# A change to a kernel

A Trainium2 kernel in raw Bass. Each change is traced through the code before it is run; then its result is given, and at the end why.

## The inputs

From the reference program:

~~~python
D_MODEL = 1024
BATCH = 1
SEQ = 1024
DEPTH = 2
DEC_BATCH = 8
DEC_SEQ = 1
PAST_LEN = 4096
PAGE_SIZE = 128
N_EVEN = (DEPTH + 1) // 2
N_ODD = DEPTH // 2
N_MOD = 6
EPS = 1e-6
NEG = -1e30
CONV_CH = D_MODEL // 2
CONV_W = 3
HG_WIDTH = D_MODEL // 2
HG_DK = 128
HG_HEADS = HG_WIDTH // HG_DK
HG_CHUNK = 64
EVEN_SPLITS = (CONV_CH, 2 * CONV_CH, 3 * CONV_CH, 3 * CONV_CH + HG_WIDTH,
               3 * CONV_CH + 2 * HG_WIDTH, 3 * CONV_CH + 3 * HG_WIDTH)
EVEN_IN = 3 * CONV_CH + 4 * HG_WIDTH
EVEN_OUT = CONV_CH + HG_WIDTH
MLA_HEADS = 8
NOPE = 128
ROPE_D = 64
V_D = 128
Q_LORA = 384
KV_LORA = 256
ROPE_THETA = 10000.0
MLA_SCALE = (NOPE + ROPE_D) ** -0.5
Q_BLOCK = 128
D_FF = ((8 * D_MODEL // 3 + 255) // 256) * 256
kernel_name = 'hybrid_conv_hgrn2_mla_adaln_decode_step'
F32 = jnp.float32
~~~

The reference program's inputs, by name, type and shape:

~~~text
x_prompt: float32 [1, 1024, 1024]
x_sample: float32 [8, 1, 1024]
c_prompt: float32 [1, 1024]
c_sample: float32 [8, 1024]
cache_conv: float32 [1, 8, 2, 512]
state_hgrn: float32 [1, 8, 4, 128, 128]
cache_ckv: float32 [1, 320, 128, 256]
cache_krope: float32 [1, 320, 128, 64]
page_table: int32 [8, 32]
w_ada: float32 [2, 1024, 6144]
b_ada: float32 [2, 6144]
norm_mix: float32 [2, 1024]
norm_ffn: float32 [2, 1024]
w_in_even: float32 [1, 1024, 3584]
conv_w: float32 [1, 3, 512]
hg_lb_logits: float32 [1, 512]
hg_gnorm: float32 [1, 128]
w_out_even: float32 [1, 1024, 1024]
w_dqkv: float32 [1, 1024, 704]
q_norm: float32 [1, 384]
w_uq: float32 [1, 384, 1536]
kv_norm: float32 [1, 256]
w_uk: float32 [1, 256, 8, 128]
w_uv: float32 [1, 256, 8, 128]
w_o: float32 [1, 1024, 1024]
w_gu: float32 [2, 1024, 5632]
w_down: float32 [2, 2816, 1024]
norm_final: float32 [1024]
~~~

## The kernel

This version passes the check below. Parts that the changes do not touch are left out, as marked.

~~~python
from contextlib import ExitStack
import concourse.bass as bass
import numpy as np
from concourse import mybir
F = mybir.dt.float32
R = mybir.dt.float32r
I32 = mybir.dt.int32
ACT = mybir.ActivationFunctionType
ALU = mybir.AluOpType
AX = mybir.AxisListType
RMAX = bass.bass_isa.ReduceOp.max
P = 128
D = 1024
KT = D // P
T = 1024
NS = 8
N = T + NS
# ... lines 18 to 20 left out
TB = T // P
EPS = 1e-6
CG = 4
GC = P // CG
NEG = -1e30
HEADS = 4
CH = 64
# ... lines 28 to 35 left out
ROPE = 64
HR = ROPE // 2
CT = 2
QT = 3
MLA_SCALE = (P + ROPE) ** -0.5
# ... lines 41 to 45 left out
PIECES = [(d, h * NBL // 2, NBL // 2) for d in range(4) for h in range(2)] + [(d, 0, NBL) for d in range(4, BL)]
AW = 256
ADA_SHIFT_SCALE = 2 * KT // 2
ADA_MIX = 3 * KT // 2
ADA_LAYER = 6 * KT // 2
EARLY_BANKS = (4, 5, 0, 1)
# ... lines 52 to 74 left out
HI_MIX, HI_OUT, HI_FFN0, HI_LAT, HI_CQ, HI_CKV, HI_FFN1 = (NC * n for n in (0, KT, 2 * KT, 3 * KT, 4 * KT, 4 * KT + QT, 4 * KT + QT + CT))
# ... lines 76 to 97 left out
def unit(u):
    d, small = divmod(u, 2)
    return (d % 2, d // 2, True) if small else (d % 2, TB - 1 - d // 2, False)
class InOrder:
# ... lines 102 to 114 left out
    def enter_from(self, i, per, first):
        self.start, self.per = self.base + self.n, per
        self.base, self.n = i * per + (self.start - first * per), 0
# ... lines 118 to 124 left out
def trunk(nc, x_prompt, x_sample, c_prompt, c_sample, cache_conv, state_hgrn, cache_ckv, cache_krope,
# ... lines 126 to 130 left out
    with ctx:
# ... lines 132 to 135 left out
        xT = sb("xT", [P, KT, N])
# ... lines 137 to 142 left out
        ident = sb("ident", [P, P])
# ... lines 144 to 150 left out
        siluc = sb("siluc", [P, KT, 1 + NS])
# ... lines 152 to 162 left out
        used = {}
        def lay(stage, name, shape, dt=F):
            at = used.get(stage, 0)
            used[stage] = at + int(np.prod(shape[1:])) * 4 + 31 & ~31
            assert used[stage] <= ARENA, (name, used[stage], ARENA)
            return nc.alloc_sbuf_tensor_at(name, shape, dt, offset=at0 + at)
        b_adaT = vec0[:, 0:96].rearrange("p (l i) -> p l i", l=2)
        gT = vec0[:, 96:128].rearrange("p (s l k) -> p s l k", s=2, l=2)
        finT = vec1[:, 0:8]
        convT = vec1[:, 8:20].rearrange("p (w j) -> p w j", w=3)
        gnT = vec1[:, 20:21]
        qnT = vec1[:, 21:24]
        kvnT = vec1[:, 24:26]
        cT = vec1[:, 26:98].rearrange("p (n k) -> p n k", k=KT)
        xtok = lay("set", "xtok", [P, TB, D])
        xstok = lay("set", "xstok", [NS, D])
        sqtok = lay("set", "sqtok", [P, D])
        adare = lay("set", "adare", [P, 4, AW])
        rtok = lay("set", "rtok", [P, TB + 1])
        drt = lay("roots", "drt", [P, TB + 1, P])
        rows0 = lay("set", "rows0", [P, P])
        rows1 = lay("set", "rows1", [98, P])
        rows2 = lay("set", "rows2", [64, P])
        hf = lay("mix", "hf", [P, N])
        hk = lay("mix", "hk", [P, N])
        hq = lay("mix", "hq", [P, N])
        hv = lay("mix", "hv", [P, N])
        ug = lay("mix", "ug", [P, N + 2])
# ... lines 191 to 209 left out
        sil = [lay("ffn", f"sil{c}", [P, CW]) for c in range(NC)]
        NH = 6
        used["high"] = 4 * most * N * 2 - NH * CW * 4
        htmp = [lay("high", f"htmp{b}", [P, CW]) for b in range(NH)]
        atmp = [lay("ffn", f"atmp{c}", [P, CW]) for c in range(NC)]
        used["norm"] = used["ffn"]
        adaw = [lay("norm", f"adaw{b}", [P, KT, AW]) for b in range(2)]
        adar = lay("norm", "adar", [P, AW])
        us = lay("norm", "us", [P, KT, NS])
        used["early"], used["late"] = used["high"], 70912
        used["late0"] = used["late"]
        acc_early = [lay("early", f"acce{c}", [P, CW]) for c in range(NC)]
        acc_late = [lay("late", f"accl{c}", [P, CW]) for c in range(NC)]
        kr = lay("keep", "kr", [P, N])
        rc = lay("keep", "rc", [P, N])
        rsn = lay("keep", "rsn", [P, N])
        sw = [lay("keep", f"sw{c}", [P, CW]) for c in range(NC)]
        os32 = lay("keep", "os32", [P, MH, NS])
# ... lines 228 to 248 left out
        used["lat"] = used["pair"] = used["tail"] = used["keep"]
        qn = lay("lat", "qn", [P, 2, N])
        used["ckv"] = used["lat"]
        acc_ckv = [lay("ckv", f"acck{c}", [P, CW]) for c in range(NC)]
        qr = lay("lat", "qr", [P, N])
        used["pair"] = used["lat"]
        ckv32 = lay("lat", "ckv32", [P, CT, N])
        wukw = lay("lat", "wukw", [P, CT, MH * P])
        used["kv"] = used["lat"]
        used["lat"] = max(used["lat"], 4 * most * N * 2)
# ... lines 259 to 268 left out
        assert used["pair"] <= used["kv"]
        kn = lay("kv", "kn", [P, 2, N])
        vv = lay("kv", "vv", [P, TB, 2 * P])
        used["tok"] = used["kv"]
        quarter("kv", 3)
        assert used["kv"] <= used["late0"]
# ... lines 275 to 292 left out
        adae = [nc.alloc_sbuf_tensor_at(f"adae{i}", [P, KT, 2 * AW], F, offset=w_at - (2 - i // 2) * KT * N * 4 + i % 2 * 2 * KT * AW * 4)
                for i in range(ADA_SHIFT_SCALE // 2)]
        UQ = MH * (P + ROPE)
        wuqw = [free_h[:, 0:UQ], free_h[:, UQ:2 * UQ], free_l[:, 0:UQ]]
        used["own"] = 0
        wow = [lay("own", f"wow{w}", [P, MH, AW]) for w in range(2)]
        used["own"] = max(used["own"], used["keep"])
        wow += [lay("own", f"wow{w}", [P, MH, AW]) for w in range(2, 4)]
        assert used["own"] <= used["high"] - NH * CW * 4
        used["tail"] = used["kv"] - 2 * 5120 - 8192 - 8256
        wuvw = lay("tail", "wuvw", [P, CT, MH * P])
        own = lay("tail", "own", [P, D])
        ytok = [lay("fin", f"ytok{b}", [P, D]) for b in range(2)]
# ... lines 306 to 308 left out
        w34 = ctx.enter_context(nc.psum_tensor("bank34", [P, 1024], F))
        w56 = ctx.enter_context(nc.psum_tensor("bank56", [P, 1024], F))
        b7 = ctx.enter_context(nc.psum_tensor("bank7", [P, 512], F))
        bank = [t[:] for t in low] + [w[:, 512 * j:512 * j + 512] for w in (w34, w56) for j in range(2)] + [b7[:]]
        sbank = [w34, w56]
        vecs_loaded, ident_ready = map(sem, ("vecs_loaded", "ident_ready"))
        x_loaded = [sem(f"x_loaded{i}") for i in range(2)]
        ssq_ready, rtok_ready = map(sem, ("ssq_ready", "rtok_ready"))
        vec_bank, vec_ready, xt_bank, xt_dve = map(sem, ("vec_bank", "vec_ready", "xt_bank", "xt_dve"))
        ada_part = sem("ada_part")
        siluc_ready, ada_used, ada_copied, ada_back, ada_bank, mod_ready = map(
            sem, ("siluc_ready", "ada_used", "ada_copied", "ada_back", "ada_bank", "mod_ready"))
# ... lines 321 to 328 left out
        hi_ready, lo_ready = sem("hi_ready"), sem("lo_ready")
# ... lines 330 to 371 left out
        def _(sp):
            def load(g, b, dst, src):
                sp.wait_ge(w_split, g + 1)
                sp.sem_inc(turns, 1)
                sp.dma_start(dst, src).then_inc(w_loaded[b], 32)
            def load_ada(l, a, b):
                sp.wait_ge(ada_used, a + ADA_LAYER * l + 1)
# ... lines 379 to 392 stand in the diff
            def head_weights(s):
                load(G_IN + s, s % 2, wst[s % 2][:], win[:, :, Z_ORDER[s % 7], s // 7, :])
            def mixer():
                for h in range(HEADS):
                    for u in range(7):
                        if h > 0 or u > 1:
                            head_weights(7 * h + u)
                        if h == 0 and u == 3:
                            for a in range(ADA_SHIFT_SCALE + 2, ADA_MIX):
# ... lines 402 to 407 left out
            def out_proj():
# ... lines 409 to 411 left out
                for p, (k0, k1_) in enumerate(X_PARTS):
                    sp.wait_ge(lo_ready, HI_OUT + ROWS0 * (NC - 1) + k1_ if k1_ < KT else HI_FFN0)
                    sp.dma_start(xT[:, k0:k1_, :], x_rest[:, k0:k1_, :]).then_inc(x_back[p], 16)
# ... lines 415 to 449 left out
            def pair_weights(r, first, end):
# ... lines 451 to 455 left out
                for u in range(first, end):
# ... lines 457 to 459 left out
                    elif u == 2:
# ... lines 461 to 465 left out
                    elif u < 5:
                        load(g + u, b, wst[b][:, 0:CT, :], wk[:, :, bass.ds(r, 1), u - 3, :].rearrange("p k o m -> p k (o m)"))
                    elif u == 5:
# ... lines 469 to 482 left out
            def tokens_out(first, end):
                for i in range(first, end):
                    b = i % 4
                    rows = P if i < TB else NS
# ... lines 487 to 489 left out
                    sp.dma_start(dst_c, ctok[b][0:rows, 0:CT * P]).then_inc(tk_saved[b], 16)
                    sp.dma_start(dst_r, ctok[b][0:rows, CT * P:PW]).then_inc(tk_saved[b], 16)
# ... lines 492 to 521 left out
            def final():
                sp.wait_ge(conv_out, 1)
                for dst, r0, n in ((conv_prompt.rearrange("o b w (j p) -> (o b w j) p", p=P), 0, 8),
                                   (conv_sample.rearrange("o n w (j p) -> (o n w j) p", p=P), 8, 64)):
                    sp.dma_start(dst, crow[r0:r0 + n, :]).then_inc(saved, 16)
                for i in range(TB + 1):
                    b = i % 2
                    sp.wait_ge(yt_out[b], 2 * (i // 2) + 2)
                    dst = y_prompt[0, i * P:(i + 1) * P, :] if i < TB else y_sample.rearrange("n o d -> (n o) d")
                    sp.dma_start(dst, ytok[b][0:P if i < TB else NS, :]).then_inc(yt_saved[b], 16)
# ... lines 532 to 537 left out
            for b in range(2):
                sp.sem_inc(ada_loaded[b], 16 * ADA_SHIFT_SCALE // 2)
# ... lines 540 to 550 left out
        def _(pool):
# ... lines 552 to 576 left out
            def model_lows(hi0):
                for c in range(NC):
                    w = CW if c < NC - 1 else LASTP
                    for k in range(KT):
                        pool.wait_ge(hi_ready, hi0 + KT * c + k + 1)
# ... lines 582 to 612 left out
            def ffn(l, g0, hi0, after):
                model_lows(hi0)
                g = g0
                for f0, n in FFN_CHUNKS:
# ... lines 617 to 628 left out
                    if f0 + n == FT:
                        split_and_add(g, after)
# ... lines 631 to 699 left out
        def _(act):
            def high(dst, src, ready=hi_ready):
                nc.scalar.copy(dst, src).then_inc(ready, 1)
            def square(inst, k, c, src):
                if k == 0:
                    dst = acc_of[inst][c]
                else:
# ... lines 707 to 709 left out
                    dst = sq[j % 2]
                w = src.shape[-1]
                nc.scalar.activation(dst[:, 0:w], src, ACT.Square).then_inc(sq_ready, 1)
            def model_squares(inst, ready):
                for k in range(KT):
                    for c in range(NC):
                        ready(k, c)
                        square(inst, k, c, xT[:, k, cols(c)])
            def root(inst, c, scale):
                act.wait_ge(ss_ready, NC * inst + c + 1)
# ... lines 720 to 729 stand in the diff
                    nc.scalar.activation(h[:, 0:w], h[:, 0:w], ACT.Identity, bias=shift).then_inc(hi_ready, 1)
            def sample_highs(inst):
                act.wait_ge(us_ready, SAMPLE_NORM[inst] + 1)
                nc.scalar.copy(hh[:, :, T:N], us[:]).then_inc(ush_ready, 1)
            def model_norm(inst, ht0, which):
                root(inst, 0, 1.0 / D)
                late = inst == 5
                for c in range(NC):
                    if c + 1 < NC and not (late and c == 1):
                        root(inst, c + 1, 1.0 / D)
                    model_highs(ht0, which, c)
                    if late and c == 1:
                        root(inst, c + 1, 1.0 / D)
                sample_highs(inst)
            def ada_rows(a, b):
                act.wait_ge(ada_used, a + 1 + 2)
                act.wait_ge(ada_back, a + 1)
                nc.scalar.copy(adar[:], bank[4 + b][:, 0:AW]).then_inc(ada_copied, 1)
            def updated(g):
                return lambda k, c: act.wait_ge(bank_free[c], g + k + 2)
            def setup():
                for dst, src in ((rows1[26:34, :], c_prompt.rearrange("o (i p) -> (o i) p", p=P)),
                                 (rows1[34:98, :], c_sample.rearrange("n (i p) -> (n i) p", p=P)),
                                 (rows0[0:96, :], b_ada.rearrange("l (i p) -> (l i) p", p=P)),
                                 (rows0[96:112, :], norm_mix.rearrange("l (i p) -> (l i) p", p=P)),
                                 (rows0[112:128, :], norm_ffn.rearrange("l (i p) -> (l i) p", p=P)),
                                 (rows1[0:8, :], norm_final.rearrange("(i p) -> i p", p=P)),
                                 (rows1[8:20, :], conv_w.rearrange("o w (j p) -> (o w j) p", p=P)),
                                 (rows1[20:21, :], hg_gnorm),
                                 (rows1[21:24, :], q_norm.rearrange("o (i p) -> (o i) p", p=P)),
                                 (rows1[24:26, :], kv_norm.rearrange("o (i p) -> (o i) p", p=P)),
# ... lines 761 to 787 stand in the diff
                nc.scalar.activation(hk[:, cols(c)], bank[c][:, 0:CW], ACT.Sigmoid, scale=-1.0).then_inc(bank_free[c], 1)
            def split_high(g):
                b = g % 2
                act.wait_ge(w_loaded[b], 32 * (g // 2 + 1))
                act.wait_ge(bank_ready[NC - 1], g + 1)
                nc.scalar.copy(whi[b][:], wst[b][:]).then_inc(w_hi, 1)
            def head_norm(h):
                act.wait_ge(oacc_ready, h + 1)
                for c in range(NC):
                    nc.scalar.activation(hsq[c], oacc[:, cols(c)], ACT.Square).then_inc(hsq_ready, 1)
                def root_of(c, src):
                    nc.scalar.activation(hsq[c], src[:, 0:CW], ACT.Sqrt, bias=EPS, scale=1.0 / P).then_inc(hrt_ready, 1)
# ... lines 800 to 808 left out
            def mixer():
                for h in range(HEADS):
# ... lines 811 to 813 left out
                    def tokens(task, dst):
                        act.wait_ge(wk_ready, WK * h + task + 1)
                        nc.scalar.copy(dst, bank[5].rearrange("p (b k) -> p b k", b=4)).then_inc(wk_free, 1)
# ... lines 817 to 826 left out
                    if h == 0:
                        ada_rows(ADA_SHIFT_SCALE, 0)
                        ada_rows(ADA_SHIFT_SCALE + 1, 1)
                    for c in range(NC):
                        filled(SLOT_V, c)
                        nc.scalar.copy(hv[:, cols(c)], bank[c][:, 0:CW]).then_inc(bank_free[c], 1)
                        if h == 0 and c < 2:
                            ada_rows(ADA_SHIFT_SCALE + 2 + c, c)
# ... lines 835 to 846 left out
                    for c in range(NC):
                        filled(SLOT_G, c)
                        nc.scalar.activation(xT[:, h + HEADS, cols(c)], bank[c][:, 0:CW], ACT.Sigmoid).then_inc(gsig_ready, 1)
# ... lines 850 to 857 left out
            def first_rows(c):
# ... lines 859 to 861 left out
                for k in range(ROWS0):
                    high(hh[:, k, cols(c)], xT[:, k, cols(c)])
            def out_proj():
                head_norm(HEADS - 1)
                for c in range(NC):
                    act.wait_ge(y_ready, NC * (HEADS - 1) + c + 1)
                    high(hh[:, ROWS0, cols(c)], xT[:, ROWS0, cols(c)])
                ready = updated(G_OUT)
                for m in range(KT):
# ... lines 871 to 873 left out
                    for c in range(NC):
                        ready(m, c)
                        square(1, m, c, xT[:, m, cols(c)])
            def ffn(l, g0, inst, ht0):
                if l == 0:
                    act.wait_ge(mod_ready, 3)
                model_norm(inst, ht0, 2 * l + 1)
                g = g0
                for f0, n in FFN_CHUNKS:
                    act.wait_ge(bank_ready[NC - 1], g + READY0[NC - 1])
                    with_ada = l == 0 and f0 < ADA_LAYER // 2
                    with nc.scalar.Fori(0, n) as i:
                        m0 = i * 3 + 3 * (FT * l + f0)
                        for c in range(NC):
                            act.wait_ge(bank_ready[c], 2 * i + g + 1 + READY0[c])
                            act.wait_ge(act_ready, m0 + c + 1)
                            nc.scalar.activation(sil[c][:], bank[c][:, 0:CW], ACT.Silu).then_inc(bank_free[c], 1)
# ... lines 891 to 894 left out
                        for c in range(NC):
                            act.wait_ge(act_ready, m0 + c + 1 + NC)
                            high(one(ahi[:, bass.ds(i, 1), cols(c)]), atmp[c][:], ahi_ready)
                    g += 2 * n + KT
                model_squares(2 if l == 0 else 6, updated(g - KT))
            def swap_halves(dst, src, n, done):
# ... lines 901 to 903 left out
            def latents():
                act.wait_ge(mod_ready, 4)
# ... lines 906 to 924 left out
            def projections(r, between=lambda step: None):
                g = r * PAIR_SLOTS + G_PAIR
                def out_of(u, c, dst):
                    act.wait_ge(bank_ready[c], g + u + 1 + READY0[c])
                    nc.scalar.copy(dst, bank[c][:, 0:CW]).then_inc(bank_free[c], 1)
# ... lines 930 to 943 left out
            def attention(r):
# ... lines 945 to 954 left out
                def page_probs(d):
# ... lines 956 to 961 left out
                    nc.scalar.activation(pd[:, 0:w], bank[6][:, 0:w], ACT.Exp, bias=negm[:, d:d + 1], scale=MLA_SCALE,
                                         accum_out=part_sum[:, d:d + 1]).then_inc(dp_ready, 1)
                def probs(u):
# ... lines 965 to 968 left out
                    src = bank[1] if small else w34
                    nc.scalar.activation(pp[u % 2][:, 0:w], src[:, 0:w], ACT.Exp, bias=amx[u % 2][:, 1:2],
                                         scale=MLA_SCALE, accum_out=amx[u % 2][:, 2:3]).then_inc(p_ready, 1)
# ... lines 972 to 978 left out
                def output(u):
                    e, q, small = unit(u)
                    act.wait_ge(ao_ready, u0 + u + 1 + 2)
                    high(hh[:, O0 + e, q * P:(q + 1) * P], bank[0][:, 0:P], oh_ready)
# ... lines 983 to 1003 left out
            def pairs():
                def between(step):
                    if step[0] == "query":
                        e, c = step[1:]
                        if e == 0:
                            root(4, c, 1.0 / (CT * P))
                        else:
                            act.wait_ge(kr_ready, NC)
                            for k in range(CT):
                                act.wait_ge(ht_ready, 81 + CT * c + k + 1)
                                high(hh[:, QT + k, cols(c)], ckv32[:, k, cols(c)])
                    elif step[0] == "rotated":
                        act.wait_ge(kr_ready, NC)
                        nc.scalar.copy(kr[ROPE:P, :], kr[0:ROPE, :]).then_inc(kr2_ready, 1)
                        act.wait_ge(qs_ready, 1)
                        swap_halves(qsw[:], bank[6][0:ROPE, 0:MH * NS].rearrange("p (h n) -> p h n", h=MH), 2, qs_sw)
                    else:
                        e, c = step[1:]
                        tokens(3 * e + c)
                        if e == 1 and c == NC - 1:
                            for i in range(6, TB + 1):
                                tokens(i)
                def tokens(i):
                    b, rows = i % 4, P if i < TB else NS
                    act.wait_ge(tk_ready, i + 1)
                    act.wait_ge(tk_saved[b], 32 * (i // 4) + 32)
                    nc.scalar.copy(ctok[b][0:rows, :], bank[3 + i % 2][0:rows, 0:PW]).then_inc(tk_taken, 1)
                projections(0, between)
# ... lines 1032 to 1039 left out
                for w in range(4):
                    act.dma_start(wow[w][:], w_o[0].rearrange("(h p) (w m) -> p w h m", p=P, m=AW)[:, w]).then_inc(wow_loaded, 16)
                ready = updated(G_FFN1 - KT)
                for k in range(KT):
                    for c in range(NC):
                        ready(k, c)
                        square(5, k, c, xT[:, k, c * CW:c * CW + (CW if c < NC - 1 else LASTP)])
                    if k == 2:
                        weights_of(r)
            def final():
                for c in range(NC):
                    root(6, c, 1.0 / D)
                act.wait_ge(conv_bank, 1)
                nc.scalar.copy(crow[:], bank[0][0:72, 0:P]).then_inc(conv_out, 1)
                for i in range(TB + 1):
                    b, rows = i % 2, P if i < TB else NS
                    act.wait_ge(yt_bank[1], i + 1)
                    act.wait_ge(yt_saved[b], 16 * (i // 2) + 16)
                    nc.scalar.copy(ytok[b][0:rows, 512:D], bank[4 + 2 * b][0:rows, :]).then_inc(yt_out[b], 1)
# ... lines 1059 to 1072 left out
        def _(dve):
# ... lines 1074 to 1078 left out
            def column_roots(inst, c):
                rs_c = bank[SS_BANKS[inst][c]][:, 0:CW]
                if inst == 0:
                    dve.wait_ge(ss_ready, c + 1)
                    return rs_c
                dve.wait_ge(rt_ready, NC * inst + c + 1)
# ... lines 1085 to 1091 stand in the diff
                    rs_c = column_roots(inst, c)
                    w = CW if c < NC - 1 else LASTP
                    for k in range(KT):
                        m = KT * c + k
                        if m >= NH:
# ... lines 1097 to 1102 stand in the diff
                order(v.tensor_tensor(us[:], us[:], a[:, :, 1:1 + NS], ALU.mult))
                v.tensor_tensor(us[:], us[:], shift[:, :, 1:1 + NS], ALU.add).then_inc(us_ready, 1)
                dve.wait_ge(ush_ready, SAMPLE_NORM[inst] + 1)
                v.tensor_tensor(hl[:, :, T:N], us[:], hh[:, :, T:N].bitcast(F), ALU.subtract).then_inc(ls_ready, 1)
            def add_to_x(c, m, gate, src, turn, order=order):
                w = CW if c < NC - 1 else LASTP
                if c == NC - 1:
                    order(v.tensor_tensor(gtmp[:], src[:, w:CW], one(gate[:, bass.ds(m, 1), 1:1 + NS]), ALU.mult))
                xc = one(xT[:, bass.ds(m, 1), c * CW:c * CW + w])
                ins = v.scalar_tensor_tensor(xc, src[:, 0:w], one(gate[:, bass.ds(m, 1), 0:1]), xc, ALU.mult, ALU.add)
                if c == NC - 1:
                    order.put(ins)
                    xs = one(xT[:, bass.ds(m, 1), T:N])
# ... lines 1116 to 1120 left out
            def modulation(group, l, first, end, norms):
                dve.wait_ge(ada_bank, group + 1)
                order(v.tensor_tensor(mod[:, l, first:end], bank[6][:, first * 9:end * 9].rearrange("p (i n) -> p i n", n=9),
                                      b_adaT[:, l, first:end].unsqueeze(2).to_broadcast([P, end - first, 9]), ALU.add))
                for s in norms:
                    order(v.scalar_tensor_tensor(amp[:, 2 * l + s], mod[:, l, 24 * s + KT:24 * s + 2 * KT], 1.0,
# ... lines 1127 to 1155 stand in the diff
                for g in range(1, CG):
                    ins = v.tensor_tensor(sel[:], sel[:], ident[:, g * GC:g * GC + 1 + NS], ALU.add)
                    if g == CG - 1:
                        ins.then_inc(vec_ready, 1)
                    else:
                        order(ins)
            def vectors():
                for n, dst, src in ((0, vec0[:], bank[6][:, 0:P]), (1, vec1[:], bank[6][:, P:P + 98]),
                                    (2, cconv[:], bank[6][:, 256:320].rearrange("p (n w j) -> p n w j", n=NS, w=2))):
                    dve.wait_ge(vec_bank, n + 1)
                    v.tensor_copy(dst, src).then_inc(vec_ready, 1)
# ... lines 1167 to 1172 left out
            def blocks(t, first=0, n=NBL):
                return t[:, first * BL:(first + n) * BL].rearrange("p (b t) -> p b t", t=BL)
            def head_tail(h):
# ... lines 1176 to 1182 left out
                for c in range(NC):
                    dve.wait_ge(hrt_ready, NC * h + c + 1)
                    order(v.reciprocal(rs[:], hsq[c]))
                    dve.wait_ge(bank_free[c], G_IN + 7 * h + SLOT_G + 2)
                    order(v.scalar_tensor_tensor(oacc[:, cols(c)], oacc[:, cols(c)], gnT, rs[:], ALU.mult, ALU.mult))
                    y = xT[:, h + HEADS, cols(c)]
                    v.tensor_tensor(y, y, oacc[:, cols(c)], ALU.mult).then_inc(y_ready, 1)
            def head(h):
# ... lines 1191 to 1195 left out
                yc, yo = xT[:, h:h + 1, :], xT[:, h + HEADS:h + HEADS + 1, :]
# ... lines 1197 to 1224 left out
                def keys(b):
                    if b > 2:
                        dve.wait_ge(ki_used, 7 * h + b - 2)
                    if b > 1:
                        w = (b - 1) * BL
                        order.put(v.tensor_tensor(kiv[b % 2][:, :, 0:w], kiv[(b - 1) % 2][:, :, 0:w],
                                              fc[:, :, b - 1].unsqueeze(2).to_broadcast([P, NCH, w]), ALU.mult))
# ... lines 1232 to 1238 left out
                def product(n):
                    d, first, nb = PIECES[n]
                    if first == 0:
# ... lines 1242 to 1248 left out
                    v.tensor_tensor(ed[n % 2][:, 0:nb * w].rearrange("p (b t) -> p b t", t=w), blocks(mq, first, nb)[:, :, d:BL],
                                    blocks(hk, first, nb)[:, :, 0:w], ALU.mult).then_inc(e_ready, 1)
                def weigh(n):
                    d, first, nb = PIECES[n]
                    w = BL - d
                    src = bank[6 + n % 2][:, 0:nb * w].rearrange("p (b t) -> p b t", t=w)
                    o = blocks(oacc, first, nb)[:, :, d:BL]
                    val = blocks(hv, first, nb)[:, :, 0:w]
                    if d == 0:
                        v.tensor_tensor(o, src, val, ALU.mult).then_inc(bc_free[n % 2], 1)
                        dve.wait_ge(bc_free[n % 2], BC[n % 2] * h + n // 2 + 2)
                    else:
                        t = dtmp[:, 0:nb * w].rearrange("p (b t) -> p b t", t=w)
                        v.tensor_tensor(t, src, val, ALU.mult).then_inc(bc_free[n % 2], 1)
# ... lines 1263 to 1276 left out
                def states(n):
                    dve.wait_ge(wk_ready, WK * h + 4 + n + 1)
                    for q in range(4):
                        c = 4 * n + q
                        src = bank[5][:, q * P:(q + 1) * P]
# ... lines 1282 to 1327 left out
                v.tensor_tensor(dg, ident[:].unsqueeze(1).to_broadcast([P, NS, P]),
                                hv[:, T:N].unsqueeze(2).to_broadcast([P, NS, P]), ALU.mult).then_inc(dv_ready, 1)
# ... lines 1330 to 1332 left out
                for half in range(2):
                    rows = slice(CH * half, CH * half + CH)
                    v.tensor_copy(am[rows, :, CH * half + BL:CH * half + CH],
                                  w34[rows, 0:512].rearrange("p (c t) -> p c t", t=CH)[:, :, BL:CH]).then_inc(a_taken, 1)
                v.tensor_tensor(blocks(qb), blocks(qb), cp[:].unsqueeze(2).to_broadcast([P, NBL, BL]), ALU.mult).then_inc(qe_ready, 1)
# ... lines 1338 to 1412 left out
            def rope(dst, c, src, rows, done, turn):
                s = sw[c][0:rows, :]
                order(v.tensor_tensor(s, s, rsn[0:rows, cols(c)], ALU.mult))
                v.tensor_tensor(dst, src, rc[0:rows, cols(c)], ALU.mult).then_inc(bank_free[c], 1)
                dve.wait_ge(bank_free[c], turn + 1)
                v.tensor_tensor(dst, dst, s, ALU.add).then_inc(done, 1)
# ... lines 1419 to 1584 left out
            def shares(r):
# ... lines 1586 to 1588 left out
                v.tensor_tensor(selt[:], selw[:], total[:].unsqueeze(2).to_broadcast([P, 2, MH]), ALU.mult).then_inc(fill_out, 1)
            def contexts(r):
# ... lines 1591 to 1593 left out
                v.tensor_tensor(ctxs[:, bass.ds(2 * r, 2), :, :], ctx8[:, :, 0:CT, :],
                                rden[:].unsqueeze(2).to_broadcast([P, 2, CT, MH]), ALU.mult).then_inc(fill_out, 1)
# ... lines 1596 to 1656 left out
            def final():
                for c in range(NC):
                    rs_c = column_roots(6, c)
                    for k in range(KT):
                        x = xT[:, k, cols(c)]
                        v.scalar_tensor_tensor(x, x, finT[:, k:k + 1], rs_c, ALU.mult, ALU.mult).then_inc(f_ready, 1)
                for i in range(TB + 1):
                    b, rows = i % 2, P if i < TB else NS
                    dve.wait_ge(yt_bank[0], i + 1)
                    dve.wait_ge(yt_saved[b], 16 * (i // 2) + 16)
                    v.tensor_copy(ytok[b][0:rows, 0:512], bank[3 + 2 * b][0:rows, :]).then_inc(yt_out[b], 1)
# ... lines 1668 to 1681 left out
        def _(pe):
# ... lines 1683 to 1687 left out
            def part(g, b, c, nk, hi, lo, ready=None, ready_k=None, rows=P, w=CW):
# ... lines 1689 to 1693 left out
                for k in range(nk):
# ... lines 1695 to 1697 left out
                    last = three(bank[c][0:rows, 0:w], whi[b][:, k, 0:rows], wlo[b][:, k, 0:rows], hi[:, k, at],
                                 lo[:, k, at], k == 0, k == nk - 1)
                last.then_inc(bank_ready[c], 1)
            def slot(g, b, nk, hi, lo, ready=None, after=None, rows=P):
                for c in range(NC):
                    part(g, b, c, nk, hi, lo, ready, rows=rows)
                    if after:
                        after(c)
            def two_slots(g, nk, hi, lo, ready=None, ready_k=None, after=None, late_sums=None):
                for b, c in ((0, 0), (0, 1), (1, 0), (0, 2), (1, 1), (1, 2)):
# ... lines 1708 to 1714 left out
                    if after:
                        after(b, c)
            def sums(inst, first=0, end=NC):
                for c in range(first, end):
# ... lines 1719 to 1725 left out
            def lows_ready(hi0, nk):
                return lambda c: pe.wait_ge(lo_ready, hi0 + nk * (c + 1))
            def model_lows_ready(hi0, inst):
                def ready(c, k):
                    pe.wait_ge(lo_ready, hi0 + KT * c + k + 1)
# ... lines 1731 to 1733 left out
            def ada(a, i, b, l=0):
                pe.wait_ge(ada_loaded[b], 16 * i + 16 * (ADA_LAYER // 2) * l + 16)
                pe.wait_ge(ada_copied, a + ADA_LAYER * l + 1)
                for k in range(KT):
                    rows = slice(k % CG * GC, k % CG * GC + 1 + NS)
                    ins = mm(bank[4 + b][rows, 0:AW], siluc[:, k, :], adaw[b][:, k, :], start=k < CG, stop=k >= KT - CG)
# ... lines 1740 to 1743 left out
            def ada_turned(a, i, b, l=0):
                pe.wait_ge(ada_copied, a + ADA_LAYER * l + 1 + 2)
                pe.sem_inc(turns, 1)
                for q in range(AW // P):
                    ins = mm(bank[6][:, bass.ds(i * 36 + (2 * b + q) * 9, 9)], adar[:, q * P:(q + 1) * P], sel[:],
                             start=True, stop=True)
                ins.then_inc(ada_back, 1)
            def ada_done(n):
                pe.wait_ge(ada_back, n + 1)
# ... lines 1753 to 1790 stand in the diff
                mm(bank[SS_BANKS[0][c]][:, 0:CW], ones[:], drt[:].rearrange("p i t -> p (i t)")[:, cols(c)], start=True, stop=True
                   ).then_inc(ss_ready, 1)
            def early(a):
                if a % 2 == 0:
                    pe.wait_ge(page_in[a // 2], 16)
                if a >= 4:
                    pe.wait_ge(ada_copied, 2 + a - 4 + 1)
                for k in range(KT):
                    rows = slice(k % CG * GC, k % CG * GC + 1 + NS)
                    ins = mm(bank[EARLY_BANKS[a % 4]][rows, 0:AW], siluc[:, k, :], adae[a // 2][:, k, a % 2 * AW:(a % 2 + 1) * AW],
# ... lines 1801 to 1803 left out
            def early_turned(a):
                pe.wait_ge(ada_copied, 2 + a + 1)
                for q in range(AW // P):
# ... lines 1807 to 1832 left out
            def head(h):
# ... lines 1834 to 1846 left out
                def transposes(task, src):
# ... lines 1848 to 1853 left out
                    for q in range(4):
                        t = (4 * (task % 2) + q) * P
                        ins = nc.tensor.transpose(bank[5][:, q * P:(q + 1) * P], src[:, t:t + P], ident[:])
# ... lines 1857 to 1867 left out
                def outer(n):
                    pe.wait_ge(wk_free, WK * h + 4 + n + 1)
                    for q in (0, 2, 1, 3):
                        c = 4 * n + q
                        rows = slice(CH * (c % 2), CH * (c % 2) + CH)
# ... lines 1873 to 1875 left out
                        ins = mm(bank[5][:, q * P:(q + 1) * P], ktok[rows, c // 2, :], vtok[rows, c // 2, :], start=True, stop=True)
# ... lines 1877 to 1896 left out
                if h == 0:
# ... lines 1898 to 1902 left out
                    steps[SLOT_F, 0] = [lambda: column_roots(NC - 1)]
# ... lines 1904 to 1906 left out
                    steps[SLOT_CG, 0] = [lambda: pe.wait_ge(mod_ready, 2)] + steps[SLOT_CG, 0]
# ... lines 1908 to 1910 left out
                first = [(u, c) for u in range(2) for c in range(NC)]
                if h == 0:
                    first = [(0, 0), (0, 1), (1, 0), (0, 2), (1, 1), (1, 2)]
# ... lines 1914 to 1918 left out
            def out_proj():
# ... lines 1920 to 1934 left out
                with nc.tensor.Fori(1, KT // 2) as i:
                    for b in range(2):
                        j = 2 * i + (ADA_MIX - 4) // 2 + b
                        def after(c):
# ... lines 1939 to 2022 left out
            def ropes(r, d):
                for half in range(2):
                    pe.wait_ge(rope_in[2 * (d % 2) + half], 64 * (r * (STEPS // 2) + d // 2 + 1))
# ... lines 2026 to 2039 left out
            def page_scores(r, d, half):
                n = d // 4
                filled(r, "keys", d, 2 * half + 1)
                if half == 0:
# ... lines 2044 to 2046 left out
                    if d % 4 == 0:
                        for part_ in range(3):
                            for g in range(CG):
                                rows = slice(0, P) if part_ < CT else slice(g % 2 * ROPE, g % 2 * ROPE + ROPE)
                                mm(bank[6][g * GC:g * GC + MH, 2 * P:2 * P + NS], q2[rows, part_, n, :], ktn[rows, part_, :],
                                   start=part_ == 0, stop=part_ == CT)
                for part_ in range(3):
                    for g in range(CG):
                        rows = slice(0, P) if part_ < CT else slice(g % 2 * ROPE, g % 2 * ROPE + ROPE)
# ... lines 2056 to 2077 left out
            def peaks(r):
# ... lines 2079 to 2081 left out
                nc.tensor.transpose(bank[5][0:2, 0:P], last_m[:], ident[:]).then_inc(fill_ready, 1)
            def weights(r):
# ... lines 2084 to 2086 left out
                nc.tensor.transpose(bank[5][:, 0:2], wx, ident[0:2, 0:2]).then_inc(fill_ready, 1)
# ... lines 2088 to 2106 left out
            def attention(r):
# ... lines 2108 to 2110 left out
                def turned(u):
                    e, q, small = unit(u)
                    pe.wait_ge(pn_ready, u0 + u + 1)
                    for half, bk in ((0, 2), (1, 7)):
# ... lines 2115 to 2123 left out
                        ins.then_inc(pt_bank[half], 1)
# ... lines 2125 to 2194 left out
            def pairs():
                def tokens(i):
                    b = i % 2
                    ts, rows = (slice(i * P, (i + 1) * P), P) if i < TB else (slice(T, N), NS)
# ... lines 2199 to 2202 left out
                    nc.tensor.transpose(bank[3 + b][0:rows, CT * P:PW], kr[0:ROPE, ts], ident[0:ROPE, 0:ROPE]).then_inc(tk_ready, 1)
# ... lines 2204 to 2227 left out
                def between(step):
                    if step == 0:
                        sample_queries()
                        pe.wait_ge(ht_ready, 87)
                        pe.wait_ge(kr_ready, NC)
                        pe.wait_ge(lo_ready, HI_FFN1)
                        return
                    if step <= TB + 1:
                        tokens(step - 1)
                    if 5 <= step < 5 + MH:
                        latent_query(step - 5)
                    if 4 <= step < 4 + MH:
                        latent_weights(step - 4)
                    if step == 4 + MH:
                        pe.wait_ge(kr2_ready, 1)
                        pe.wait_ge(tk_taken, TB + 1)
                        first_scores(0)
# ... lines 2245 to 2253 left out
            def final():
# ... lines 2255 to 2257 left out
                nc.tensor.transpose(bank[0][0:72, 0:P], cout[:].rearrange("p s w j -> p (s w j)"), ident[:]).then_inc(conv_bank, 1)
                pe.wait_ge(f_ready, NC * KT)
                for i in range(TB + 1):
                    b = i % 2
                    ts, rows = (slice(i * P, (i + 1) * P), P) if i < TB else (slice(T, N), NS)
                    if i >= 2:
                        pe.wait_ge(yt_out[b], 2 * (i // 2))
                    for half in range(2):
                        for q in range(4):
                            ins = nc.tensor.transpose(bank[3 + 2 * b + half][0:rows, q * P:(q + 1) * P], xT[:, 4 * half + q, ts], ident[:])
                        ins.then_inc(yt_bank[half], 1)
            pe.sem_inc(ada_used, 2 + ADA_SHIFT_SCALE)
# ... lines 2270 to 2307 left out
~~~

## The check

Each version is built for the chip and then run in the instruction-level simulator with its race detector on. The run must end, and the outputs must be finite and agree with the reference within bounds. A version can fail by a data race, a semaphore race, a deadlock, NaN or inf, wrong values, a read of memory that it has not written, or a refusal by the build. The simulator fills memory that was never written with NaN and refuses most reads of bytes that still belong to an earlier tile. The race detector takes semaphore waits and drains, with what follows from them, as order. Queue order serves between TensorE's matmuls and transposes, except in the row-tile case below; on another engine it does not order a compute instruction's write after an earlier compute instruction's read, whatever the distance. It also counts as data races, when nothing orders them, two engines on one PSUM bank and 32-partition quadrant, reads included; two matmuls from different row tiles of one tiling mode into one bank and quadrant; and two Pool instructions in which different Q7 cores both read or both write the same 16 partitions, the cores being counted from each operand's start partition. A wait on an engine's compute instruction covers its earlier compute instructions. Most reads of SBUF or PSUM bytes last written under another tensor's name are refused, padding included.

## Change 1, to the kernel above

~~~diff
--- before.py
+++ after.py
@@ -379,14 +379,15 @@
                 sp.dma_start(adaw[b][:], w_ada[l].rearrange("(k p) (w m) -> p k w m", p=P, m=AW)[:, :, bass.ds(a, 1), :]
                              .rearrange("p k o m -> p k (o m)")).then_inc(ada_loaded[b], 16)
             def setup():
-                for i in range(TB):
-                    sp.dma_start(xtok[:, i, :], x_prompt[0, i * P:(i + 1) * P, :]).then_inc(x_loaded[i // 4], 16)
-                sp.dma_start(xstok[:], x_sample.rearrange("n o d -> (n o) d")).then_inc(x_loaded[1], 16)
                 for i in range(ADA_SHIFT_SCALE // 2):
                     sp.dma_start(adae[i][:], w_ada[0].rearrange("(k p) (w m) -> p k w m", p=P, m=2 * AW)[:, :, i, :]
                                  ).then_inc(page_in[i], 16)
-                    if i % 2 == 1:
-                        head_weights(i // 2)
+                for half in range(2):
+                    for i in range(4 * half, 4 * half + 4):
+                        sp.dma_start(xtok[:, i, :], x_prompt[0, i * P:(i + 1) * P, :]).then_inc(x_loaded[half], 16)
+                    if half == 1:
+                        sp.dma_start(xstok[:], x_sample.rearrange("n o d -> (n o) d")).then_inc(x_loaded[1], 16)
+                    head_weights(half)
                 for a in range(ADA_SHIFT_SCALE, ADA_SHIFT_SCALE + 2):
                     load_ada(0, a, a % 2)
             win = w_in_even[0].rearrange("(k p) (z j m) -> p k z j m", p=P, z=7, m=P)
@@ -720,10 +721,10 @@
                 if NC * inst + c > 0:
                     act.wait_ge(rs_ready, NC * inst + c)
                 nc.scalar.activation(rt[:], bank[SS_BANKS[inst][c]][:, 0:CW], ACT.Sqrt, bias=EPS, scale=scale).then_inc(rt_ready, 1)
-            def model_highs(ht0, which, c):
+            def model_highs(ht0, which, c, ks=range(KT)):
                 l, s = divmod(which, 2)
                 w = CW if c < NC - 1 else LASTP
-                for k in range(KT):
+                for k in ks:
                     act.wait_ge(ht_ready, ht0 + KT * c + k + 1)
                     h, shift = htmp[(KT * c + k) % NH], mod[:, l, 24 * s + k, 0:1]
                     nc.scalar.activation(hh[:, k, c * CW:c * CW + w], h[:, 0:w], ACT.Identity, bias=shift)
@@ -761,27 +762,30 @@
                                  (rows2[:], cache_conv.rearrange("o n w (j p) -> (o n w j) p", p=P))):
                     act.dma_start(dst, src).then_inc(vecs_loaded, 16)
                 act.wait_ge(rtok_ready, 1)
-                for i in range(TB + 1):
-                    rows = P if i < TB else NS
-                    src = xtok[:, i, :] if i < TB else xstok[:]
-                    if i % 4 == 0 and i < TB:
-                        act.wait_ge(x_loaded[i // 4], 64 + 16 * (i // 4))
-                    if i > 0:
-                        act.wait_ge(ssq_ready, i)
-                    nc.scalar.activation(sqtok[0:rows, :], src, ACT.Square, accum_out=rtok[0:rows, i:i + 1]).then_inc(ssq_ready, 1)
-                    if i == 3:
-                        act.wait_ge(vec_ready, 2)
-                        nc.scalar.activation(siluc[:].rearrange("p k n -> p n k"), cT, ACT.Silu).then_inc(siluc_ready, 1)
-                act.wait_ge(ssq_ready, TB + 1)
-                nc.scalar.activation(rtok[:], rtok[:], ACT.Sqrt, bias=EPS, scale=1.0 / D).then_inc(ssq_ready, 1)
+                act.wait_ge(vec_ready, 2)
+                nc.scalar.activation(siluc[:].rearrange("p k n -> p n k"), cT, ACT.Silu).then_inc(siluc_ready, 1)
+                token_squares(0)
                 act.wait_ge(mod_ready, 1)
-                model_highs(0, 0, 0)
+                model_highs(0, 0, 0, range(0, 4))
+                token_squares(1)
+                model_highs(0, 0, 0, range(4, KT))
                 model_highs(0, 0, 1)
                 act.wait_ge(ss_ready, NC)
                 forget(0, 0)
                 model_highs(0, 0, 2)
                 sample_highs(0)
                 act.dma_start(x_rest, xT[:]).then_inc(x_saved, 16)
+            def token_squares(half):
+                act.wait_ge(x_loaded[half], 64 + 16 * half)
+                first, end = (0, 4) if half == 0 else (4, TB + 1)
+                for i in range(first, end):
+                    rows = P if i < TB else NS
+                    src = xtok[:, i, :] if i < TB else xstok[:]
+                    if i > 0:
+                        act.wait_ge(ssq_ready, i + half)
+                    nc.scalar.activation(sqtok[0:rows, :], src, ACT.Square, accum_out=rtok[0:rows, i:i + 1]).then_inc(ssq_ready, 1)
+                act.wait_ge(ssq_ready, end + half)
+                nc.scalar.activation(rtok[:, first:end], rtok[:, first:end], ACT.Sqrt, bias=EPS, scale=1.0 / D).then_inc(ssq_ready, 1)
             def forget(h, c):
                 act.wait_ge(bank_ready[c], G_IN + 7 * h + SLOT_F + 1 + READY0[c])
                 nc.scalar.activation(hf[:, cols(c)], bank[c][:, 0:CW], ACT.Sigmoid)
@@ -1085,7 +1089,7 @@
                 v.reciprocal(rs_c, rt[:]).then_inc(rs_ready, 1)
                 dve.wait_ge(rs_ready, NC * inst + c + 1)
                 return rs_c
-            def model_norm(inst, ht0, hi0, which, after=None):
+            def model_norm(inst, ht0, hi0, which, after=None, between=None):
                 l, s = divmod(which, 2)
                 a, shift = amp[:, which], mod[:, l, 24 * s:24 * s + KT]
                 for c in range(NC):
@@ -1097,6 +1101,8 @@
                             dve.wait_ge(lo_ready, hi0 + m - NH + 1)
                         v.scalar_tensor_tensor(htmp[m % NH][:, 0:w], xT[:, k, c * CW:c * CW + w], a[:, k, 0:1], rs_c[:, 0:w],
                                                ALU.mult, ALU.mult).then_inc(ht_ready, 1)
+                        if between and c == 0:
+                            between(k)
                     if after and c in after:
                         after[c]()
                 order(v.tensor_tensor(us[:], xT[:, :, T:N], rs_c[:, LASTP:CW].unsqueeze(1).to_broadcast([P, KT, NS]), ALU.mult))
@@ -1127,29 +1133,35 @@
                                                  gT[:, s, l, :].unsqueeze(2).to_broadcast([P, KT, 9]), ALU.add, ALU.mult))
                 dve.sem_inc(mod_ready, 1)
             def setup():
+                for b in EARLY_BANKS:
+                    order(v.memset(bank[b][:, 0:AW], 0.0))
                 v.memset(rtok[:], 1.0).then_inc(rtok_ready, 1)
-                for n in range(2 * KT):
-                    half, k = divmod(n, KT)
-                    dve.wait_ge(xt_bank, n + 1)
-                    v.tensor_copy(xT[:, k, half * (T // 2):(half + 1) * (T // 2)], bank[n % 6]).then_inc(xt_dve, 1)
-                    if n == 1:
-                        vectors()
-                    elif n == KT:
-                        selection()
-                dve.wait_ge(xt_bank, 2 * KT + 1)
-                v.tensor_copy(xT[:, :, T:N], bank[7][:, 0:KT * NS].rearrange("p (k n) -> p k n", k=KT)).then_inc(xt_dve, 1)
+                vectors()
+                selection()
                 for a in range(ADA_SHIFT_SCALE):
-                    if a == 4:
-                        roots()
                     dve.wait_ge(ada_part, CG * a + CG)
                     v.tensor_copy(adare[:, a % 4, :], bank[EARLY_BANKS[a % 4]][:, 0:AW]).then_inc(ada_copied, 1)
                 modulation(0, 0, 0, 2 * KT, (0,))
-                model_norm(0, 0, HI_MIX, 0)
-            def roots():
-                dve.wait_ge(ssq_ready, TB + 2)
-                order(v.reciprocal(rtok[:], rtok[:]))
-                v.tensor_tensor(drt[:], ident[:].unsqueeze(1).to_broadcast([P, TB + 1, P]),
-                                rtok[:].unsqueeze(2).to_broadcast([P, TB + 1, P]), ALU.mult).then_inc(rtok_ready, 1)
+                for n in range(KT):
+                    input_out(n)
+                roots(0)
+                model_norm(0, 0, HI_MIX, 0, between=second_half)
+            def input_out(n):
+                half, k = divmod(n, KT)
+                dve.wait_ge(xt_bank, n + 1)
+                v.tensor_copy(xT[:, k, half * (T // 2):(half + 1) * (T // 2)], bank[n % 6]).then_inc(xt_dve, 1)
+            def second_half(k):
+                input_out(KT + k)
+                if k == KT - 1:
+                    dve.wait_ge(xt_bank, 2 * KT + 1)
+                    v.tensor_copy(xT[:, :, T:N], bank[6][:, 0:KT * NS].rearrange("p (k n) -> p k n", k=KT)).then_inc(xt_dve, 1)
+                    roots(1)
+            def roots(half):
+                first, end = (0, 4) if half == 0 else (4, TB + 1)
+                dve.wait_ge(ssq_ready, end + half + 1)
+                order(v.reciprocal(rtok[:, first:end], rtok[:, first:end]))
+                v.tensor_tensor(drt[:, first:end, :], ident[:].unsqueeze(1).to_broadcast([P, end - first, P]),
+                                rtok[:, first:end].unsqueeze(2).to_broadcast([P, end - first, P]), ALU.mult).then_inc(rtok_ready, 1)
             def selection():
                 dve.wait_ge(ident_ready, 2)
                 order(v.tensor_copy(sel[:], ident[:, 0:1 + NS]))
@@ -1753,38 +1765,42 @@
                 pe.sem_inc(ada_bank, 1)
             def setup():
                 pe.wait_ge(ident_ready, 2)
-                for half in range(2):
-                    pe.wait_ge(x_loaded[half], 64 + 16 * half)
-                    for k in range(KT):
-                        n = KT * half + k
-                        if n >= 6:
-                            pe.wait_ge(xt_dve, n - 6 + 1)
-                        for q in range(4):
-                            ins = nc.tensor.transpose(bank[n % 6][:, q * P:(q + 1) * P], xtok[:, 4 * half + q, k * P:(k + 1) * P], ident[:])
-                        ins.then_inc(xt_bank, 1)
-                        if n == 1:
-                            pe.wait_ge(vecs_loaded, 16 * 11)
-                            for dst, src, m in ((bank[6][:, 0:P], rows0, P), (bank[6][:, P:P + 98], rows1, 98),
-                                                (bank[6][:, 256:320], rows2, 64)):
-                                ins = nc.tensor.transpose(dst, src[:], ident[0:m, 0:m])
-                            ins.then_inc(vec_bank, 3)
-                for k in range(KT):
-                    ins = nc.tensor.transpose(bank[7][:, k * NS:(k + 1) * NS], xstok[:, k * P:(k + 1) * P], ident[0:NS, 0:NS])
-                ins.then_inc(xt_bank, 1)
+                pe.wait_ge(vecs_loaded, 16 * 11)
+                for dst, src, m in ((bank[6][:, 0:P], rows0, P), (bank[6][:, P:P + 98], rows1, 98),
+                                    (bank[6][:, 256:320], rows2, 64)):
+                    ins = nc.tensor.transpose(dst, src[:], ident[0:m, 0:m])
+                ins.then_inc(vec_bank, 3)
                 pe.wait_ge(siluc_ready, 1)
+                pe.wait_ge(rtok_ready, 1)
                 pe.wait_ge(vec_ready, 4)
-                pe.wait_ge(xt_dve, 2 * KT + 1)
                 for a in range(ADA_SHIFT_SCALE):
                     early(a)
                     if a > 1:
                         early_turned(a - 2)
-                    if a == ADA_SHIFT_SCALE - 2:
-                        pe.wait_ge(rtok_ready, 2)
-                        for c in range(2):
-                            column_roots(c)
                 for a in range(ADA_SHIFT_SCALE - 2, ADA_SHIFT_SCALE):
                     early_turned(a)
                 ada_done(ADA_SHIFT_SCALE)
+                input_turned(0)
+                pe.wait_ge(rtok_ready, 2)
+                column_roots(0)
+                input_turned(1)
+                pe.wait_ge(mod_ready, 1)
+                for k in range(KT):
+                    ins = nc.tensor.transpose(bank[6][:, k * NS:(k + 1) * NS], xstok[:, k * P:(k + 1) * P], ident[0:NS, 0:NS])
+                ins.then_inc(xt_bank, 1)
+                pe.wait_ge(xt_dve, 2 * KT + 1)
+                pe.wait_ge(rtok_ready, 3)
+                column_roots(1)
+            def input_turned(half):
+                pe.wait_ge(x_loaded[half], 64 + 16 * half)
+                for k in range(KT):
+                    n = KT * half + k
+                    if n >= 6:
+                        pe.wait_ge(xt_dve, n - 6 + 1)
+                    for q in range(4):
+                        ins = nc.tensor.transpose(bank[n % 6][:, q * P:(q + 1) * P],
+                                                  xtok[:, 4 * half + q, k * P:(k + 1) * P], ident[:])
+                    ins.then_inc(xt_bank, 1)
             def column_roots(c):
                 if c == NC - 1:
                     pe.wait_ge(ht_ready, SS_AFTER[0, c])
~~~

### Trace

1. Hunks in order.
   - SP `setup`: the four `adae` loads (`page_in`) now go first, then `xtok` halves 0 and 1 with `xstok` (`x_loaded`), each followed by `head_weights(half)`.
   - ACT `model_highs`: gains `ks`.
   - ACT `setup`: `siluc` comes first; squares are split by `token_squares(half)`, touching `sqtok`, `rtok`, `ssq_ready`.
   - DVE `model_norm`: gains `between`.
   - DVE `setup`: memsets of banks 4, 5, 0, 1; vectors and selection early; `input_out`, `second_half`, `roots(half)` touch `xT`, `drt`, `rtok`, `rtok_ready`.
   - PE `setup`: vectors, then ada, then the halves of x; the `xstok` transposes move from bank 7 to bank 6.

2. SP counts. `x_loaded[0]` gets 4*16 = 64 and `x_loaded[1]` gets 64+16 = 80. Both consumers wait for `64 + 16 * half`, that is 64 and 80. `head_weights(0)` and `(1)` are issued once each, and the mixer skips u 0 and 1 for h = 0. These counts agree.

3. `ssq_ready`. Half 0: i = 0 has no wait, i = 1..3 wait for 1..3, the value reaches 4, `wait_ge(ssq_ready, end + half)` is 4, and the root makes 5. Half 1: i = 4 waits for 5, i = 8 waits for 9, the value reaches 10, and the root makes 11. DVE waits `end + half + 1`: 5, then 11. Only ACT increments in the printed lines. `rtok_ready` runs 1, 2, 3, and PE waits for 1, 2 and 3 in that order.

4. Are the ada banks defined? Each `early(a)` writes nine rows per 32-row group, yet `adare` copies all 128 partitions. The block that used to fill those rows is now later. The added memsets of `bank[b][:, 0:AW]` cover them, and PE reaches `early(0)` only after `vec_ready` 4, which follows them on DVE. Zero times zero in `sel` is harmless. Vector writes do not set the accumulation bits, and each group's matmul starts with `start=k < CG`. No NaN from here.

5. Bank 6. `vectors()` reads it before `vec_ready` reaches 4, and PE's `early_turned` comes after that wait. The new `xstok` transposes write columns 0:64 after `pe.wait_ge(mod_ready, 1)`, which follows `modulation`'s ordered read. Banks 0 to 5 in `input_turned(0)`: the last `early_turned(7)` waits for `ada_copied` 10, so all eight copies out are done. n = 6 waits for `xt_dve` 1, n = 8 for 3, n = 15 for 10. These turns are closed.

6. `SS_BANKS[0]` is left out. `rs_c` of column 0 is now read while n = 8..15 write banks 2, 3, 4, 5, 0, 1, 2, 3. Bank 7 would be safe, and the move of `xstok` off bank 7 fits that choice. The printed lines do not settle it.

7. Can the interleaving deadlock? DVE at k = 0 writes `htmp[0]`, then waits for `xt_bank` 9. PE has issued `column_roots(0)` and needs `xt_dve` 3, already given by the first eight copies. At k = 6 DVE waits for `lo_ready` 1, which needs high 0, and ACT does highs 0..3 before `token_squares(1)`. At k = 7 `roots(1)` waits for `ssq_ready` 11, which ACT reaches after highs 0..3 and the x load. ACT's highs 4..7 follow. No cycle.

8. Does `drt` hit live `xtok`? `lay("roots", ...)` starts at 0, so `drt` spans bytes 0..4608: `xtok` block 0 and 512 bytes of block 1. `roots(0)` comes after `xt_bank` 8 and `ssq_ready` 5, so blocks 0..3 have been read. `roots(1)` writes bytes 2048..4608, still in blocks 0 and 1. Blocks 4..7 are untouched. `column_roots(0)` needs columns 0:344, inside the 512 written by `roots(0)`. Safe.

9. `htmp` is the other early write. Formerly `model_norm` followed every use of the "set" stage; now half 1 of that stage is live beside it. Set offsets: `xtok` 0..32768, `xstok` to 36864, `sqtok` to 40960, `adare` to 45056, `rtok` 45056..45092, `rows0` from 45120. `htmp` starts at `4 * most * N * 2 - NH * CW * 4` = 8256*most - 8256, taking NC = 3 and CW = 344.

10. What is `most`? Its line is left out. FT = 2816/128 = 22. The layer-1 ada work is 24 pieces, two per trip, in chunks with `f0 < 12`, so those chunks should sum to 12: 6, 6, 5, 5 fits. The assertion on `used["own"]` needs 8256*most - 8256 to hold at least 16768 + 16384 = 33152, so `most` is at least 6. At 8, if the ffn stage starts after 66048, the norm stage ends near 91968. With `xT`, two equally large high/low buffers and 24576 of weight buffers (123648 together) that exceeds the roughly 208 KiB which the Trainium skill's SBUF page calls usable. So 6 is much the likeliest, with 7 possible.

11. With `most` = 6, `htmp[0]` starts at 41280 and each slot is 1376 bytes. `htmp[2]` spans 44032..45408, which contains all of `rtok`: columns 256..264 of the slot. At k = 2, c = 0, DVE writes `htmp[2]`, 344 columns. ACT makes high 2 and the in-place shift, then high 3, then enters `token_squares(1)` and writes `rtok[0:rows, i:i + 1]` for i = 4..8 into bytes 45072..45092.

12. Does anything hold those writes until `htmp[2]` is finished? DVE's reuse waits on `lo_ready`, so Pool's low pass reads `htmp` after the high. ACT's waits before i = 4 are `x_loaded[1]` and `ssq_ready` 5. Neither carries Pool's `lo_ready` 3. Pool's read of `htmp[2]` and ACT's write of `rtok[:, 4]` are therefore unordered. DVE's k = 2 write itself is ordered before them by `ht_ready` 4, and the reuse at m = 8 comes after `roots(1)`. The Pool pair stays open.

13. Weighing. Counts, PSUM turns, `drt` and deadlock all close. The layout overlap of `htmp[2]` with the still-live `rtok` gives a data race between Pool's read and ACT's write. The missing order exists on every schedule. The remaining doubt is the unprinted `most` (7 would clear it) and `SS_BANKS`, whose wrong value would also be a race. The forecast is a data race.

Verdict before the run: it fails with a data race (chance of passing: 32 in 100).

### Result

The version failed with a data race.

~~~text
RaceCondition: Single-core race (core 0)
WRITE(rtok_53) without proper synchronization with prior op READ(htmp2_86) which is Pool instruction #17, but this WRITE is only synchronized with Pool instructions through #7.
Prior Instruction I-4871 :  PL TensorTensor wait:S[hi_ready]>=3 out=[dt.float32r@hl_set+2064:[[8256, 128], [1, 344]]] in=[dt.float32@htmp2_86_set:[[344, 128], [1, 344]], dt.float32@hh_set+2064:[[8256, 128], [1, 344]]] op=AluOpType.subtract  update:S[lo_ready]++1
Current Instruction I-10508 : ACT Activation wait:S[ssq_ready]>=5 out=[dt.float32@sqtok_51_set:[[1024, 128], [1, 1024]], dt.float32@rtok_53_set+4:[[9, 128], [1, 1]]] in=[dt.float32@xtok_49_set+4096:[[8192, 128], [1, 1024]], 0, 1, 0] func=ActivationFunctionType.Square  update:S[ssq_ready]++1
~~~

## Trying a fix

Steps 11 and 12 found this fault: Pool's read of `htmp2`, which updates `lo_ready`, is unordered with ACT's `rtok` write waiting for `ssq_ready` 5. A wait is insufficient: `htmp2` also overwrites column 8's memset rows 8 to 127, which `roots` needs. `rtok` must move below `htmp[0]`.

~~~diff
--- before.py
+++ after.py
@@ -178,6 +178,6 @@
         xstok = lay("set", "xstok", [NS, D])
         sqtok = lay("set", "sqtok", [P, D])
+        rtok = lay("set", "rtok", [P, TB + 1])
         adare = lay("set", "adare", [P, 4, AW])
-        rtok = lay("set", "rtok", [P, TB + 1])
         drt = lay("roots", "drt", [P, TB + 1, P])
         rows0 = lay("set", "rows0", [P, P])
~~~

With `most` at 6, `htmp[0]` starts at byte 41280. `rtok` now takes 40960 to 41024 with padding and `adare` 41024 to 45120, so `rows0` and the stage total stay put. `adare` is still overlapped, but `mod_ready` 1 follows its last read. All semaphore counts are unchanged. The main risk is `SS_BANKS[0]`, left out: column 0 is safe in bank 7, but bank 2 or 3 would show a second fault. Chance of passing: 80 in 100.

The patched version passed the check.

The run confirms that this order of the two `lay` calls passes, though not on a chip. It cures the fault: `rtok` shares no byte with `htmp`, and no wait is added and no overlap given up. "`rtok` must move below `htmp[0]`" is too strong: free bytes past the last `htmp` would serve. `most` at 6 rests on left-out lines. No run tested the memset fill's loss alone.

## Why change 1 failed

The deciding rule, from the check and the message, is that a write must be ordered, by semaphore waits or drains and what follows from them, after an earlier read of the same bytes on another engine.

In the kernel before the change, `roots()` waited for all nine squares and the root before `model_norm(0, 0, HI_MIX, 0)` first wrote `htmp`.

A chip would be exposed too, since engines are unsynchronized without semaphores; a late Pool would read a row statistic as a norm value. Not run.

The trace in hindsight. The forecast was right, by the true cause. Steps 11 and 12 decided it.

Step 13 is right that the missing order exists on every schedule. Steps 12 and 13 are false where they leave the Pool pair as the only open overlap: the ordered k = 2 write also destroys the memset's fill, and that gives a foreign-name read on every schedule. With `most` = 6, i = 8 writes only 8 rows of `rtok` column 8 (bytes 45088 to 45092). Rows 8 to 127 hold what k = 2 wrote as `htmp[2]` over the memset's 1.0, and ACT's Sqrt over `rtok[:, 4:9]` reads them before `roots(1)` does. Not run separately; the patched version lacks it, as `rtok` no longer shares those bytes.

Step 10 inferred `most`, since its line is left out. The result confirms that the tiles overlap, which rules out 7. Step 6 left `SS_BANKS` open; the pass with it unchanged settles that for the simulator.

To carry over. When part of a setup phase is moved to run beside a later stage, lay out in bytes every setup tile still live against the later stage's tiles, and check both the cross-engine waits and any initial fill, such as a memset, that must survive.
